# A change to a kernel

A Trainium2 kernel in raw Bass. Each change is traced through the code before it is run; then its result is given, and at the end why.

## The inputs

From the reference program:

~~~python
D_MODEL = 1024
BATCH = 1
SEQ = 256
DEPTH = 2
GRID_W = 64
CTX_LEN = 256
EPS = 1e-6
A_WIDTH = 512
A_CONV = 3
B_HEADS = 4
B_DK = 128
B_DV = 128
B_CONV = 3
B_CHUNK = 64
B_QK = B_HEADS * B_DK
B_VW = B_HEADS * B_DV
IN_EVEN = 3 * A_WIDTH + 2 * B_QK + 2 * B_VW + 4 * B_HEADS
MIX_EVEN = A_WIDTH + B_VW
C_HEADS = 8
C_Q_LORA = 384
C_KV_LORA = 256
C_NOPE = 128
C_ROPE = 64
C_VDIM = 128
C_QBLOCK = 128
IN_ODD = C_Q_LORA + C_KV_LORA + C_ROPE
MIX_ODD = C_HEADS * C_VDIM
ROPE_BASE = 10000.0
P_HEADS = 8
P_NKEYS = 128
P_NEXP = P_NKEYS * P_NKEYS
P_DKEY = 128
P_TOPK = 16
P_BLOCK = 128
N_EVEN = (DEPTH + 1) // 2
N_ODD = DEPTH // 2
kernel_name = 'hybrid_conv_deltanet_mla_peer_dit'
~~~

The reference program's inputs, by name, type and shape:

~~~text
x: float32 [1, 256, 1024]
c: float32 [1, 1024]
ctx: float32 [1, 256, 1024]
c_ctx: float32 [1024]
w_mod: float32 [2, 1024, 6144]
b_mod: float32 [2, 6144]
norm1: float32 [2, 1024]
norm2: float32 [2, 1024]
ev_w_in: float32 [1, 1024, 3600]
ev_a_conv: float32 [1, 3, 512]
ev_qkv_conv: float32 [1, 3, 1536]
ev_a_log: float32 [1, 2, 4]
ev_dt_bias: float32 [1, 2, 4]
ev_o_norm: float32 [1, 128]
ev_w_out: float32 [1, 1024, 1024]
od_w_in: float32 [1, 1024, 704]
od_q_norm: float32 [1, 384]
od_kv_norm: float32 [1, 256]
od_w_uq: float32 [1, 384, 1536]
od_w_ukv: float32 [1, 256, 2048]
od_w_out: float32 [1, 1024, 1024]
p_w_q: float32 [2, 1024, 1024]
p_keys: float32 [2, 8, 2, 128, 64]
p_u: float32 [2, 16384, 1024]
p_v: float32 [2, 16384, 1024]
norm_f: float32 [1024]
~~~

## The kernel

This version passes the check below. Parts that the changes do not touch are left out, as marked.

~~~python
from contextlib import ExitStack
import numpy as np
import concourse.bass as bass
from concourse import mybir
F32 = mybir.dt.float32
U32 = mybir.dt.uint32
ALU = mybir.AluOpType
ACT = mybir.ActivationFunctionType
AX = mybir.AxisListType.X
P = 128
D = 1024
KT = D // P
# ... lines 13 to 20 left out
PH = 8
# ... lines 22 to 32 left out
NBANK = 8
NBANK_FIRST = 6
NBANK_SUMS = 4
# ... lines 36 to 89 left out
def qkv_groups(s, g):
    if s:
        yield from blank(2)
        g.extend(("ht", "m0", t, h) for t in (2 * s, 2 * s + 1) for h in range(2))
# ... lines 94 to 118 left out
def mixer_groups(s, g):
    tiles = (2 * s, 2 * s + 1)
# ... lines 121 to 139 left out
    if s == 0:
        g += [("ht", "p0", 0, h) for h in range(2)] + [("q0a",), ("s0", 0, 0)]
        g += [("ht", "p0", 1, h) for h in range(2)] + [("q0b",), ("q0", 0, 2)]
# ... lines 143 to 145 left out
    else:
        g += [("ht", "p0", t, h) for t in tiles for h in range(2)]
# ... lines 148 to 162 left out
def early_groups(g):
    g.append(("mcol",))
    for t in EARLY_TILES:
        g += [("ht", "m1", t, h) for h in range(2)] + [("lkv", t)] + ([("lq", t)] if t >= 2 else [])
# ... lines 167 to 177 left out
def attention_groups(g):
    g += [("ht", "m1", 3, h) for h in range(2)] + [("lkv", 3), ("lq", 3), ("ckvT", 3)]
# ... lines 180 to 182 left out
    for u in range(HC, UNITS + 3):
# ... lines 184 to 186 left out
        if u == TURN_STEP:
            g += [("ht", "p1", 2, h) for h in range(2)]
        g += [(n, v) for n, v in (("pT", u - 2), ("oT", u - 3)) if HC <= v < UNITS]
def late_groups(g):
    pair = lambda t, j: [("q1", t, j)] + [("s1", t, j, p) for p in range(2)]
    g += [("out1", 3, 0)] + pair(2, 1) + [("out1", 3, 1)] + pair(2, 2) + pair(2, 3)
    g += [("ht", "p1", 3, h) for h in range(2)]
    for j in range(4):
        g += pair(3, j)
def group_names():
    first = [("ht", "m0", t, h) for t in (0, 1) for h in range(2)]
# ... lines 198 to 231 left out
def build(nc, T, out):
    with ExitStack() as ctx:
# ... lines 234 to 264 left out
        ps = ctx.enter_context(nc.psum_tensor("ps", [P, 8, 512], F32))
# ... lines 266 to 322 left out
        S = area(27648, 2, 512)
# ... lines 324 to 405 left out
        GROUPS = group_names()
        N_FIRST = GROUPS.index(("ht", "m0", 2, 0))
        product = Order(sem("product_done"), GROUPS)
        bank_free = [sem(f"bank_free{b}") for b in range(NBANK)]
        w_landed = [sem(f"w_landed{i}") for i in range(4)]
        w_ab_landed = sem("w_ab_landed")
        half_landed = [sem(f"half_landed{i}") for i in range(4)]
        x_landed = sem("x_landed")
        consts_landed = sem("consts_landed")
        c_landed = sem("c_landed")
        row_landed = [sem(f"mod_bias_landed{i}") for i in range(4)]
        mod_done = sem("mod_chunk_done")
        mod_taken = sem("mod_chunk_taken")
        rows_stored = [sem(f"mod_rows_stored{i}") for i in range(2)]
        bc_names = [("g0", 0), ("g0", 1), ("p0", 0), ("p0", 1), ("keys0", 0), ("keys0", 1),
                    ("m1",), ("lat",), ("g1",), ("p1",), ("keys1",), ("pg0",), ("pg1",), ("nf",)]
        bc_landed = {n: sem("landed_" + "_".join(map(str, n))) for n in bc_names}
        act_steps = sem("act_steps")
        dve_steps = sem("dve_steps")
        norm_events = ([(n, t) for s in range(2) for n in ("m0", "p0") for t in (2 * s, 2 * s + 1)]
                       + [("m1", t) for t in range(NTOK)] + [("p1", t) for t in (2, 3)]
                       + [("f", t) for t in (2, 3)])
        ssq_ready = Order(sem("ssq_ready"), norm_events)
        h_ready = Order(sem("h_ready"), norm_events)
        silu_c = sem("silu_c_ready")
        rows_ready = sem("mod_rows_ready")
        rows_zero = sem("mod_rows_zeroed")
        sums_zero = sem("mod_sums_zeroed")
        column_done = sem("mod_column_turned")
        column_taken = sem("mod_column_taken")
        xa_conv = Order(sem("xa_scaled"), [(s, b) for s in range(2) for b in range(4)])
        conv_ready = Order(sem("conv_ready"), [(s, j) for s in range(2) for j in range(6)])
        centre_ready = Order(sem("centre_tap_ready"), [(s, j) for s in range(2) for j in range(6)])
        gate_taken = Order(sem("gate_block_copied"), [(s, b) for s in range(2) for b in range(4)])
        eps_ready = sem("eps_ready")
        silu_ready = Order(sem("qkv_silu_ready"), [(s, j) for s in range(2) for j in range(6)])
        square_ready = Order(sem("qk_square_ready"), [(s, j) for s in range(2) for j in range(4)])
        qk_ready = sem("qk_normed")
        ya_ready = sem("y_a_ready")
        sp_act = sem("softplus_act")
        sp_dve = sem("softplus_dve")
        pq = [(q, d) for q in range(4) for d in range(2)]
        by_chunk = [(k, k + 2) for k in range(2)]
        lg_ready = [Order(sem(f"lg_ready{k}"), [(q, d) for q in by_chunk[k] for d in range(2)]) for k in range(2)]
        a_ready = [Order(sem(f"a_ready{k}"), by_chunk[k]) for k in range(2)]
        intra_ready = [Order(sem(f"intra_ready{k}"), [(q, d) for q in by_chunk[k] for d in range(2)]) for k in range(2)]
        xy_ready = [Order(sem(f"xy_ready{k}"), [(n, q, lv) for q in by_chunk[k]
                                                for lv in BLOCK_LEVELS for n in "XY"])
                    for k in range(2)]
        bm_ready = [Order(sem(f"level_ready{k}"), [(q, lv) for q in by_chunk[k] for lv in BLOCK_LEVELS[1:]])
                    for k in range(2)]
        xzero_ready = [Order(sem(f"inverse_zeros_ready{k}"), by_chunk[k]) for k in range(2)]
        kd_ready = Order(sem("kd_ready"), pq)
        r_ready = Order(sem("r_ready"), pq)
        s_ready = Order(sem("state_ready"), ["zero"] + pq)
        osq_ready = Order(sem("o_square_ready"), list(range(NTOK)))
        yb_ready = Order(sem("y_b_ready"), list(range(NTOK)))
        x_ready = Order(sem("x_ready"), [("m0", t) for t in range(NTOK)] + [("p0", t) for t in range(NTOK)]
                        + [("m1", t) for t in (2, 3)] + [("p1", t) for t in (2, 3)])
        LATENTS = [("lkv", 0), ("lkv", 1), ("lkv", 2), ("lq", 2), ("lkv", 3), ("lq", 3)]
        lsq_ready = Order(sem("latent_square_ready"), LATENTS)
        lat_ready = Order(sem("latent_ready"), LATENTS)
        late_names = ["kv1", "ukv", "q_1", "uq_n", "uq_r", "uq_n3", "uq_r3", "ukv_3", "out1_0", "out1_1", "q1_0", "q1_1", "q1_2"]
        late_landed = {n: sem(f"w_{n}_landed") for n in late_names}
        qr_ready = Order(sem("q_rope_ready"), [2, 3])
        nmax_ready = Order(sem("row_max_ready"), list(range(2 * HC)))
        pexp_ready = Order(sem("exp_ready"), list(range(2 * HC)))
        prob_ready = Order(sem("prob_ready"), list(range(HC, 2 * HC)))
        merged_max = sem("merged_max_ready")
        alpha_ready = sem("old_share_ready")
        stored = sem("stored")
        slot_landed = [sem(f"slot_landed{k}") for k in range(RING)]
        slot_free = sem("slot_free")
        dots_ready = sem("dots_ready")
        coef_ready = sem("coef_ready")
        diag_ready = sem("diag_ready")
        ranked = sem("head_ranked")
        gmax_ready = sem("gate_max_ready")
        gexp_ready = sem("gate_exp_ready")
# ... lines 485 to 490 stand in the diff
        for i, name in enumerate(GROUPS):
            if name in FIXED_BANK:
# ... lines 493 to 498 stand in the diff
                bank = (i - (N_FIRST if i < N_ATTENTION else N_LATE)) % NBANK_SUMS
# ... lines 500 to 505 stand in the diff
            bank, before = place_of[name]
            if before:
                pe.wait_ge(bank_free[bank], before)
            return ps[:, bank, :]
        def in_bank(eng, name):
            eng.wait_ge(product.sem, product.count(name))
            return ps[:, bank_of(name), :]
        def free_bank(ins, name):
            ins.then_inc(bank_free[bank_of(name)], 1)
# ... lines 515 to 522 stand in the diff
        load_at, slot_uses, last_use = {}, [0] * 4, [None] * 4
        for name, last, slot in LOADS:
            slot_uses[slot] += 1
            load_at[name] = (slot, slot_uses[slot], last_use[slot])
            last_use[slot] = last
        def weight_slot(slot):
            return area(20480, 4096) if slot == 3 else wring[:, slot * 4096:(slot + 1) * 4096]
        def weights(eng, name):
            slot, use, _ = load_at[name]
            eng.wait_ge(w_landed[slot], 16 * use)
            return weight_slot(slot)
        def load_weight(sp, name, src):
            slot, _, before = load_at[name]
            if before is not None and before[0] == "mod":
                sp.wait_ge(mod_done, MODS.index(before[1:]) + 1)
            elif before is not None:
                sp.wait_ge(product.sem, product.count(before))
            k, n = src.shape[1], src.shape[2]
            dst = weight_slot(slot)[:, 0:k * n].rearrange("p (k n) -> p k n", k=k)
            sp.dma_start(dst, src).then_inc(w_landed[slot], 16)
        half_at = [name for name, _ in HALF_LOADS]
        def half_slot(i):
            return wring[:, (i % 4) * 2048:(i % 4 + 1) * 2048]
        def load_half(sp, i):
            c, half = half_at[i]
            if i >= 4:
                sp.wait_ge(product.sem, product.count(HALF_LOADS[i - 4][1]))
            else:
                sp.wait_ge(product.sem, product.count((("out0", 1, 1), ("q0", 0, 3))[i // 2]))
            if c == 6:
                src = T["ev_w_in"][512 * half:512 * half + 512, 3072:3584].rearrange("(k p) n -> p k n", p=P)
                dst = half_slot(i).rearrange("p (k n) -> p k n", k=4)
            else:
                src = ktiles(T["ev_w_in"], 512 * c + 256 * half, 512 * c + 256 * half + 256)
                dst = half_slot(i).rearrange("p (k n) -> p k n", k=KT)
            sp.dma_start(dst, src).then_inc(half_landed[i % 4], 16)
        def half_weights(eng, c, half):
            i = half_at.index((c, half))
            eng.wait_ge(half_landed[i % 4], 16 * (i // 4 + 1))
            return half_slot(i)
        def w_in_block(eng, s, c, b):
            if s == 0:
                w = weights(eng, ("w_in", c)).rearrange("p (k n) -> p k n", k=KT)
                return w[:, :, b * P:(b + 1) * P]
            w = half_weights(eng, c, b // 2).rearrange("p (k n) -> p k n", k=KT)
            return w[:, :, (b % 2) * P:(b % 2 + 1) * P]
        def ktiles(w, lo, hi):
            return w.rearrange("(k p) n -> p k n", p=P)[:, :, lo:hi]
        def heads(ap):
            return ap.rearrange("p (h c) -> p h c", h=HB)
        def over_heads(matrix):
            return matrix.unsqueeze(1).broadcast_to((P, HB, P))
        def over_blocks(bank):
            return bank.rearrange("p (u c) -> p u c", c=HALF)
        def by_dir(mat):
            return mat.rearrange("p (d h) c -> p d h c", d=2)
        def over_units(masks):
            return masks.unsqueeze(2).broadcast_to((P, 2, HB, HALF))
        def level_masks(lv):
            return block_mask(1 + 2 * BLOCK_LEVELS.index(lv), 2)
        block_ident = block_mask(0, 1)
        turned_masks = block_mask(NMASK - 2, 2)
        def corner(full, i, j):
            return full.rearrange("p d (h c) -> p (d h) c", h=HB)[rows_of(i), :, rows_of(j)]
        def xf_free(eng, q):
            if q % 2:
                for d in range(2):
                    for n in ("KK", "QK"):
                        taken(eng, (n, q, d))
            else:
                eng.wait_ge(product.sem, product.count(("D", q + 1, 1)))
        def per_head(col):
            return col.unsqueeze(2).broadcast_to((P, HB, P))
        def tok(t):
            return slice(t * P, (t + 1) * P)
        def unit(q, d):
            s, k = q // 2, q % 2
            return 2 * s + (k if d == 0 else 1 - k)
        INCL = (GE, LE)
        SUM_TO = (LE, GE)
# ... lines 603 to 619 left out
        def norm_pe(pe, stage, t, src):
            pe.wait_ge(h_ready.sem, h_ready.count((stage, t)))
            for half in range(2):
                name = ("ht", stage, t, half)
# ... lines 624 to 628 left out
        def norm_take(eng, copy, stage, t, half, slot, dst=None):
            bank = in_bank(eng, ("ht", stage, t, half))
            free_bank(copy((hT if dst is None else dst)[:, 4 * half:4 * half + 4, tok(slot)], bank.rearrange("p (k t) -> p k t", k=4)),
                      ("ht", stage, t, half))
# ... lines 633 to 637 left out
        def modulated_act(act, s, t):
            act.wait_ge(column_taken, N_COLUMNS)
            bank = in_bank(act, ("ht", "m0", t, 0))
# ... lines 641 to 643 left out
            free_bank(last, ("ht", "m0", t, 0))
        def modulated_dve(dve, s, t):
            dve.wait_ge(column_taken, N_COLUMNS)
            bank = in_bank(dve, ("ht", "m0", t, 1))
# ... lines 648 to 652 left out
            free_bank(last, ("ht", "m0", t, 1))
# ... lines 654 to 783 left out
        def mixer_dve(dve, s):
# ... lines 785 to 798 left out
            def chunk(q):
# ... lines 800 to 806 left out
                elif s:
# ... lines 808 to 982 left out
        def mixer_pe(pe, s):
# ... lines 984 to 1021 left out
            def first_scores():
                w = [weights(pe, ("w_out0", s, c)).rearrange("p (k n) -> p k n", k=KT) for c in range(2)]
                pe.wait_ge(ya_ready, 2)
                banks = {}
                for t in tiles:
                    for c in range(2):
                        banks[t, c] = out_bank(pe, ("out0", t, c))
                        accumulate(banks[t, c], [(m["ya"][:, k, tok(t)], w[c][:, k, :]) for k in range(4)], True, False)
# ... lines 1030 to 1032 left out
                for t in tiles:
                    taken(pe, ("ybT", t))
                    for c in range(2):
                        product.mark(accumulate(banks[t, c], [(m["yb"][:, k, tok(t)], w[c][:, 4 + k, :])
                                                              for k in range(4)], False, True), ("out0", t, c))
                w = weights(pe, ("w_q0", s, 0)).rearrange("p (k n) -> p k n", k=KT)
                for t, name in ((0, ("q0a",)), (1, ("q0b",))):
                    norm_pe(pe, "p0", t, m["hx2"][:, t, :])
                    for half in range(2):
                        taken(pe, ("ht", "p0", t, half))
# ... lines 1043 to 1177 left out
            for t in tiles:
                for half in range(2):
                    taken(pe, ("ht", "p0", t, half))
# ... lines 1181 to 1195 left out
        def qkv_pe(pe, s):
# ... lines 1197 to 1205 left out
            for t in tiles:
                for half in range(2):
                    taken(pe, ("ht", "m0", t, half))
# ... lines 1209 to 1481 left out
        def mod_dve(dve, n):
            V = nc.vector
            dve.wait_ge(row_landed[n % 4], 32 * sum(1 + is_gain(m) for m in range(n % 4, n + 1, 4)))
# ... lines 1485 to 1508 left out
        def first_block(block):
# ... lines 1510 to 1516 left out
                for n in range(N_COLUMNS):
                    load_mod(n)
                sp.dma_start(w_ab, ktiles(T["ev_w_in"], 3584, 3600)).then_inc(w_ab_landed, 16)
                sp.wait_ge(x_landed, 16)
                sp.dma_start(x[:, 2:4, :], T["x"].rearrange("(t p) d -> p t d", p=P)).then_inc(x_landed, 16)
                for c in W_IN_ORDER:
                    load_weight(sp, ("w_in", c), ktiles(T["ev_w_in"], c * 512, (c + 1) * 512))
                for n in range(N_COLUMNS, len(MODS)):
                    load_mod(n)
                mixer_dma(sp, 0)
            @block.gpsimd
            def _(pool):
                nc.gpsimd.memset(eps_col, EPS).then_inc(eps_ready, 1)
                nc.gpsimd.memset(straight[:, 0:4 * P], 0.0).then_inc(rows_zero, 1)
                nc.gpsimd.memset(diag[:, 0:4, :], 0.0).then_inc(rows_zero, 1)
                pool.dma_start(consts[:, :], T["consts"]).then_inc(consts_landed, 16)
                pool.wait_ge(rows_zero, 2)
                for n in range(4):
                    load_mod_rows(pool, n)
                pool.dma_start(iota16[:, :], T["iota16"]).then_inc(consts_landed, 16)
                pool.dma_start(conv_w[:, :, :], T["conv_w"]).then_inc(consts_landed, 16)
                pool.dma_start(alog, T["a_log"].partition_broadcast(P)).then_inc(consts_landed, 16)
                pool.dma_start(dtb, T["dt_bias"].partition_broadcast(P)).then_inc(consts_landed, 16)
                pool.dma_start(ogain, T["o_norm"].partition_broadcast(P)).then_inc(consts_landed, 16)
                for n in range(len(MODS)):
                    pool.wait_ge(rows_ready, n + 1)
                    store_mod_rows(pool, n)
                    if n:
                        wait_stored(pool, n - 1) if n > 1 else pool.wait_ge(rows_stored[0], 32)
                    if n and n + 3 < len(MODS):
                        if n <= N_COLUMNS:
                            pool.wait_ge(column_done, n)
                        load_mod_rows(pool, n + 3)
                wait_stored(pool, len(MODS) - 1)
            @block.scalar
            def _(act):
                act.wait_ge(c_landed, 16)
                nc.scalar.activation(sT, sTin, ACT.Silu).then_inc(silu_c, 1)
                act.wait_ge(eps_ready, 1)
                for t in range(2):
                    norm_act(act, "m0", t, hbuf0[0][:, t, :], (x_landed, 16))
                for t in range(2):
                    modulated_act(act, 0, t)
                act.wait_ge(consts_landed, 6 * 16)
                whole(qkv_act(act, 0))
                beside(mixer_act(act, 0), rest_act(act, 0))
            @block.vector
            def _(dve):
                nc.vector.memset(ps[:, 6:8, 0:P], 0.0).then_inc(sums_zero, 1)
                for t in range(2):
                    norm_scale_dve(dve, t, hbuf0[0][:, t, :])
                for n in range(N_COLUMNS):
                    mod_dve(dve, n)
                    column_dve(dve, n)
                for t in range(2):
                    modulated_dve(dve, 0, t)
                dve.wait_ge(consts_landed, 6 * 16)
                whole(qkv_dve(dve, 0))
                dve.sem_inc(slot_free, RING)
                dve_step(nc.vector.memset(S[:, :, :], 0.0))
                dve.sem_inc(s_ready.sem, 1)
                s_ready.done += 1
                beside(mixer_dve(dve, 0), rest_dve(dve, 0), lambda n: mod_dve(dve, n))
            @block.tensor
            def _(pe):
                pe.wait_ge(silu_c, 1)
                pe.wait_ge(sums_zero, 1)
                mod_pe(pe, 0)
                pe.wait_ge(consts_landed, 6 * 16)
                for t in range(2):
                    norm_pe(pe, "m0", t, hbuf0[0][:, t, :])
                for n in range(1, N_COLUMNS):
                    keep_busy(5, 4)
                    mod_pe(pe, n)
                    column_pe(pe, n - 1)
                keep_busy(5, 4)
                column_pe(pe, N_COLUMNS - 1)
                keep_busy(5, 4)
                whole(qkv_pe(pe, 0))
# ... lines 1596 to 1602 stand in the diff
        VALUES_SLOT = 6144 // (2 * D)
        def sums_pool(pool, G, par, k, table):
            pool.wait_ge(slot_free, G * TOPK + k + 1)
            if G == 0 and k == KEYS_SLOT:
                pool.wait_ge(product.sem, product.count(("s0", 1, 3)))
            if G == 4 * PH and k == VALUES_SLOT:
                pool.wait_ge(product.sem, product.count(("oT", UNITS - 1)))
            nc.gpsimd.indirect_dma_start(
                ring[:, k % RING, :], None, table,
                bass.IndirectOffsetOnAxis(ap=expert_cur[:, par, k:k + 1], axis=0),
            ).then_inc(slot_landed[k % RING], 16)
        def sums_of_heads_pool(pool, heads, table):
            for G in heads:
                pool.wait_ge(ranked, G + 1)
                for k in range(TOPK):
                    sums_pool(pool, G, G % 2, k, table)
        def sums_act(act, G, par, j):
            g = slice(j * GRP, (j + 1) * GRP)
            act.wait_ge(dots_ready, G * GROUPS_OF_HEAD + j + 1)
            act_step(nc.scalar.activation(acts[:, par, g], dots[:, par, g], ACT.Gelu))
            act_step(*[nc.scalar.activation(coef[:, par, k:k + 1], acts[:, par, k:k + 1], ACT.Copy,
                                            scale=gate_cur[:, par, k:k + 1])
                       for k in range(j * GRP, (j + 1) * GRP)])
            for k in range(j * GRP, (j + 1) * GRP):
                nc.scalar.activation(diag[:, k % RING, :], const(IDENT), ACT.Copy,
                                     scale=coef[:, par, k:k + 1]).then_inc(diag_ready, 1)
        def gate_exp_act(act, G):
            act.wait_ge(gmax_ready, G + 1)
            nc.scalar.activation(gate_exp[:, :], best[:, :], ACT.Exp, bias=gate_stat[:, 0:1],
                                 accum_out=gate_stat[:, 1:2]).then_inc(gexp_ready, 1)
        def head_act(act, G, par, rank_next, between=lambda: None):
            act.wait_ge(ranked, G + 1)
            for j in range(GROUPS_OF_HEAD):
                if j in STAGE_AT:
                    between()
                sums_act(act, G, par, j)
                if j == 1 and rank_next:
                    gate_exp_act(act, G + 1)
        def tile_summed(eng, T_):
            eng.wait_ge(slot_free, (T_ + 1) * SLOTS + RING)
        def tile_sum_act(act, T_, place):
            tile_summed(act, T_)
            for i in range(2):
                nc.scalar.copy(place.rearrange("p (a b) -> p a b", a=2)[rows_of(i)], sum_of(T_, i, 1 - i)).then_inc(
                    peer_crossed, 1)
        def tile_sum_dve(dve, T_, place):
            tile_summed(dve, T_)
            for i in range(2):
                nc.vector.tensor_copy(straight.rearrange("p (a b) -> p a b", a=2)[rows_of(i)], sum_of(T_, i, i)).then_inc(
                    peer_straight, 1)
            dve.wait_ge(peer_straight, 2 * T_ + 2)
            dve.wait_ge(peer_crossed, 2 * T_ + 2)
            dve_step(nc.vector.tensor_tensor(place, place, straight[:, :], ALU.add))
        def tile_open_pe(pe, T_):
            if T_ == 0:
                sum_banks_taken(pe, uses_first)
                pe.wait_ge(mod_taken, len(MODS))
            elif T_ == 5:
                for name in GROUPS[-NBANK_SUMS:]:
# ... lines 1662 to 1667 stand in the diff
            pe.wait_ge(peer_crossed, 2 * T_ + 2)
            pe.wait_ge(peer_straight, 2 * T_ + 2)
        def head_pe(pe, G, between=lambda: None):
            for j in range(GROUPS_OF_HEAD):
                if j in STAGE_AT:
                    between()
                opens = j == 0 and G % PH == 0
                if opens:
                    tile_open_pe(pe, G // PH)
                pe.wait_ge(diag_ready, G * TOPK + GRP * j + GRP)
                for c in range(2):
                    for i in range(2):
                        for s in range(GRP):
                            slot, o = (GRP * j + s) % RING, (i + s) % 2
                            last = nc.tensor.matmul(ps[rows_of(o), sum_bank(G // PH, i, c), :],
                                                    diag[rows_of(i), slot, rows_of(i)],
                                                    ring[rows_of(i), slot, D + 512 * c:D + 512 * c + 512],
                                                    start=opens, stop=True, skip_group_check=True)
                last.then_inc(slot_free, GRP)
        def scores_of(G):
            if G >= 4 * PH:
                return score1[G // PH - 2][:, G % PH, :]
            return area(16384 + G * 256, 256)
        def rank_dve(G, par):
            V, step = nc.vector, dve_step
            both = [(p, scores_of(G)[:, p * NKEY:(p + 1) * NKEY], score_left[:, p * NKEY:(p + 1) * NKEY])
                    for p in range(2)]
            square = cand[:, :].rearrange("p (a b) -> p a b", a=TOPK)
            across = (P, 2, TOPK, TOPK)
            step(*[V.max(top_val[:, p, 0:8], cur) for p, cur, _ in both])
            yield
            step(*[V.max_index(top_idx[:, p, 0:8], top_val[:, p, 0:8], cur) for p, cur, _ in both],
                 *[V.match_replace(left, top_val[:, p, 0:8], cur, -3e38) for p, cur, left in both])
            yield
            step(*[V.max(top_val[:, p, 8:16], left) for p, _, left in both])
            yield
            step(*[V.max_index(top_idx[:, p, 8:16], top_val[:, p, 8:16], left) for p, _, left in both],
                 V.tensor_tensor(square, top_val[:, 0, :].unsqueeze(2).broadcast_to((P, TOPK, TOPK)),
                                 top_val[:, 1, :].unsqueeze(1).broadcast_to((P, TOPK, TOPK)), ALU.add))
            yield
            step(V.max(best[:, 0:8], cand[:, :]))
            yield
            step(V.max_index(best_pos[:, 0:8], best[:, 0:8], cand[:, :]),
                 V.match_replace(cand_left[:, :], best[:, 0:8], cand[:, :], -3e38),
                 V.tensor_scalar(gate_stat[:, 0:1], best[:, 0:1], -1.0, None, ALU.mult))
            yield
            step(V.max(best[:, 8:16], cand_left[:, :]))
            dve_step.eng.sem_inc(gmax_ready, 1)
            yield
            step(V.max_index(best_pos[:, 8:16], best[:, 8:16], cand_left[:, :]))
            yield
            step(V.tensor_scalar(pos_ab[:, 0, :], best_pos[:, :], 4, None, ALU.logical_shift_right),
                 V.tensor_scalar(pos_ab[:, 1, :], best_pos[:, :], 15, None, ALU.bitwise_and))
            yield
            step(V.tensor_tensor(onehot[:, :, :, :], iota16[:, :].unsqueeze(1).unsqueeze(1).broadcast_to(across),
                                 pos_ab[:, :, :].unsqueeze(3).broadcast_to(across), ALU.is_equal))
            yield
            step(V.tensor_tensor(onehot[:, :, :, :], onehot[:, :, :, :],
                                 top_idx[:, :, :].unsqueeze(2).broadcast_to(across), ALU.mult))
            yield
            step(V.tensor_reduce(sel_ab[:, :, :], onehot[:, :, :, :], AX, ALU.add))
            yield
            dve_step.eng.wait_ge(gexp_ready, G + 1)
            step(V.scalar_tensor_tensor(out=expert_cur[:, par, :], in0=sel_ab[:, 0, :],
                                        scalar=float(NKEY), in1=sel_ab[:, 1, :], op0=ALU.mult, op1=ALU.add),
                 V.reciprocal(gate_stat[:, 2:3], gate_stat[:, 1:2]))
            yield
            step(V.tensor_scalar(gate_cur[:, par, :], gate_exp[:, :], gate_stat[:, 2:3], None, ALU.mult))
            dve_step.eng.sem_inc(ranked, 1)
            yield
        RANK_FROM = 9
        RANK_EARLY = TOPK - RANK_FROM
        RANK_STEPS = 14
        STAGE_AT = range(TOPK // GRP)
        SUM_AT = 3
        RANKS = [rank_dve(G, G % 2) for G in range(6 * PH)]
        def rank_steps(rank, first, last):
            for _ in range(first, last):
                next(rank)
        def head_dve(dve, G, place, rank_next, rank_after, between=lambda starts: None, sum_before=lambda: None):
# ... lines 1748 to 1764 left out
        def heads_dve(dve, heads, between=lambda starts: None, at_head=lambda G: None):
            first, last = heads[0] // PH, heads[-1] // PH
            ranks = {G: RANKS[G] for G in heads}
            for G in heads:
                T_ = G // PH
                at_head(G)
                head_dve(dve, G, tile_place(T_), ranks.get(G + 1), ranks.get(G + 2), between,
                         (lambda: tile_sum_dve(dve, T_ - 1, tile_place(T_ - 1))) if T_ > first and G % PH == 0
                         else (lambda: None))
            tile_sum_dve(dve, last, tile_place(last))
        def tile_place(T_):
            return hx2[:, T_, :] if T_ < NTOK else hx2_1[T_ - 2]
# ... lines 1777 to 1798 left out
        def by_part(stages):
# ... lines 1800 to 1802 left out
            def between(starts):
# ... lines 1804 to 1807 left out
                elif opened[0]:
# ... lines 1809 to 1811 left out
        def weave_at(G):
            return sum(G >= first for first in EARLY_AT)
# ... lines 1814 to 1818 left out
        def turned_act(act, t):
            taken(act, ("mcol",))
            bank = in_bank(act, ("ht", "m1", t, 0))
# ... lines 1822 to 1825 left out
            free_bank(last, ("ht", "m1", t, 0))
        def turned_dve(dve, t):
            taken(dve, ("mcol",))
            bank = in_bank(dve, ("ht", "m1", t, 1))
# ... lines 1830 to 1834 left out
            free_bank(last, ("ht", "m1", t, 1))
        def latent_pe(pe, name, t):
            taken(pe, ("ht", "m1", t, 0))
# ... lines 1838 to 1842 left out
            yield
            taken(pe, ("ht", "m1", t, 1))
            product.mark(accumulate(bank[:, 0:n], pairs[4:8], False, True), (name, t))
        LATENT_PLACE = {"lkv": (QL, KVL, 0), "lq": (0, QL, 1)}
        def latent_act(act, name, t):
            lo, n, i = LATENT_PLACE[name]
            bank = in_bank(act, (name, t))
            col = slice(2 * t + i, 2 * t + i + 1)
            act_step(nc.scalar.activation(lat[t][:, lo:lo + n], bank[:, 0:n], ACT.Square, accum_out=lssq[:, col]))
            if name == "lkv":
                for at in range(QL + KVL, QL + KVL + (2 if t < 2 else 1) * ROPE, ROPE):
                    act_step(nc.scalar.copy(lat[t][:, at:at + ROPE], bank[:, KVL:KVL + ROPE]))
            lsq_ready.mark(nc.scalar.activation(lrst[:, col], lssq[:, col], ACT.Sqrt, bias=eps_col, scale=1.0 / n),
                           (name, t))
        def rope(dve, dst, src, t, nh, tmp, last_read=None):
            V = nc.vector
            s4, d4 = (v.rearrange("p (h a b n) -> p h a b n", h=nh, a=2, b=2) for v in (src, dst))
            cs = [rope_cs[:, t - 2, i].unsqueeze(1).broadcast_to((P, nh, 2, 16)) for i in range(2)]
            tmps = [tmp[:, i, 0:nh * 32].rearrange("p (h a n) -> p h a n", h=nh, a=2) for i in range(4)]
            parts = [(0, 0), (1, 1), (1, 0), (0, 1)]
            ins = [V.tensor_tensor(tmps[i], s4[:, :, :, b, :], cs[c], ALU.mult) for i, (b, c) in enumerate(parts)]
            if last_read is None:
                dve_step(*ins)
            else:
                free_bank(ins[-1], last_read)
                dve_step(*ins[:-1])
                taken(dve, last_read)
            dve_step(V.tensor_tensor(d4[:, :, :, 0, :], tmps[0], tmps[1], ALU.subtract),
                     V.tensor_tensor(d4[:, :, :, 1, :], tmps[2], tmps[3], ALU.add))
        def latent_dve(dve, name, t):
            lo, n, i = LATENT_PLACE[name]
            dve.wait_ge(lsq_ready.sem, lsq_ready.count((name, t)))
            r = lrst[:, 2 * t + i:2 * t + i + 1]
            dve_step(nc.vector.reciprocal(r, r))
            bank = in_bank(dve, (name, t))
            free_bank(nc.vector.scalar_tensor_tensor(out=lat[t][:, lo:lo + n], in0=bank[:, 0:n], scalar=r,
                                                     in1=lat_gain[:, lo:lo + n], op0=ALU.mult, op1=ALU.mult), (name, t))
            taken(dve, (name, t))
            if name == "lkv" and t >= 2:
                kr, kr2 = (lat[t][:, at:at + ROPE] for at in (QL + KVL, QL + KVL + ROPE))
                rope(dve, kr, kr, t, 1, ktmp)
                dve_step(nc.vector.tensor_copy(kr2, kr))
            assert lat_ready.events[lat_ready.done] == (name, t)
            lat_ready.done += 1
            dve.sem_inc(lat_ready.sem, 1)
        def turn_latent_pe(pe, name, t):
            TR = nc.tensor.transpose
            source = {"ckvT": "lkv", "cqT": "lq"}[name]
            pe.wait_ge(lat_ready.sem, lat_ready.count((source, t)))
            lo, n, _ = LATENT_PLACE[source]
            bank = out_bank(pe, (name, t))
            for k in range(n // P):
                last = TR(bank[:, k * P:(k + 1) * P], lat[t][:, lo + k * P:lo + (k + 1) * P], const(IDENT))
            if name == "ckvT":
                last = TR(bank[:, 256:384], lat[t][:, QL + KVL:], const(IDENT))
            product.mark(last, (name, t))
        def turn_latent_act(act, name, t):
            bank = in_bank(act, (name, t))
            if name == "ckvT":
                act_step(nc.scalar.copy(krT[:, tok(t)], bank[:, 256:384]))
                free_bank(nc.scalar.copy(ckvT[t], by_tokens(bank[:, 0:256])), (name, t))
            else:
                free_bank(nc.scalar.copy(cqT[t], by_tokens(bank[:, 0:384])), (name, t))
        def ukv_of(pe, t):
            return late_weights(pe, *(("ukv_3", w_ukv_3) if t == 3 else ("ukv", w_ukv)), 2)
        def keys_pe(pe, t, g):
            taken(pe, ("ckvT", t))
            w = ukv_of(pe, t)
            bank = out_bank(pe, ("kn", t, g))
            for i in range(4):
                c = (4 * g + i) * P
                last = accumulate(bank[:, i * P:(i + 1) * P], [(w[:, k, c:c + P], ckvT[t][:, k, :]) for k in range(2)])
            product.mark(last, ("kn", t, g))
        def keys_take(eng, copy, t, g):
            free_bank(copy(knT[:, 4 * g:4 * g + 4, tok(t)], by_tokens(in_bank(eng, ("kn", t, g)))), ("kn", t, g))
        def values_pe(pe, t, c):
            w = ukv_of(pe, t)
            bank = out_bank(pe, ("v", t, c))
            product.mark(accumulate(bank, [(ckvT[t][:, k, :], w[:, k, D + 512 * c:D + 512 * c + 512])
                                           for k in range(2)]), ("v", t, c))
# ... lines 1923 to 1928 stand in the diff
                    product.mark(nc.tensor.matmul(out_bank(pe, ("mcol",))[:, 0:32], mod_rows1, const(IDENT)[0:32, 0:32],
                                                  start=True, stop=True), ("mcol",))
                yield from blank(3)
                norm_pe(pe, "m1", t, xn[t])
                yield
                yield
                for name in ("lkv", "lq") if t >= 2 else ("lkv",):
                    yield from latent_pe(pe, name, t)
                    yield
                yield from blank(2)
                for name in ("ckvT", "cqT") if t >= 2 else ("ckvT",):
                    turn_latent_pe(pe, name, t)
                yield
                yield
                for g in range(2):
                    keys_pe(pe, t, g)
                    yield
                for c in range(2):
                    values_pe(pe, t, c)
                    yield
        def early_act(act, tiles):
            copy = nc.scalar.copy
            for t in tiles:
                if t == 0:
                    free_bank(copy(small[:, 800:832], in_bank(act, ("mcol",))[:, 0:32]), ("mcol",))
                norm_act(act, "m1", t, xn[t], (x_ready.sem, x_ready.count(("p0", max(t, 1)))))
                yield from blank(3)
                turned_act(act, t)
                yield
                yield
                for name in ("lkv", "lq") if t >= 2 else ("lkv",):
                    yield
                    latent_act(act, name, t)
                    yield
                yield from blank(2)
                for name in ("ckvT", "cqT") if t >= 2 else ("ckvT",):
                    turn_latent_act(act, name, t)
                yield
                yield
                for g in range(2):
                    keys_take(act, copy, t, g)
                    yield
                for c in range(2):
                    values_take(act, copy, t, c)
                    yield
        def early_dve(dve, tiles):
            dve.wait_ge(bc_landed["lat",], 48)
            for t in tiles:
                yield
                norm_scale_dve(dve, t, xn[t], "m1")
                yield
                yield
                turned_dve(dve, t)
                yield
                yield from blank(3)
                for name in ("lkv", "lq") if t >= 2 else ("lkv",):
                    latent_dve(dve, name, t)
                    yield
                    yield
                yield
                yield
                for g in range(2):
                    yield
                for c in range(2):
                    yield
                dve.wait_ge(product.sem, product.count(("v", t, 1)))
        SC = float(NOPE + ROPE) ** -0.5
        def nope_pe(pe, t, g):
            taken(pe, ("cqT", t))
            w = late_weights(pe, *(("uq_n3", w_uq_n3) if t == 3 else ("uq_n", w_uq_n)), 3)
            bank = out_bank(pe, ("qn", t, g))
            for i in range(4):
                c = (4 * g + i) * P
                last = accumulate(bank[:, i * P:(i + 1) * P], [(w[:, k, c:c + P], cqT[t][:, k, :]) for k in range(3)])
            product.mark(last, ("qn", t, g))
        def rope_pe(pe, t):
            taken(pe, ("cqT", t))
            w = late_weights(pe, *(("uq_r3", w_uq_r3) if t == 3 else ("uq_r", w_uq_r)), 3)
            bank = out_bank(pe, ("qr", t))
            product.mark(accumulate(bank, [(cqT[t][:, k, :], w[:, k, :]) for k in range(3)]), ("qr", t))
# ... lines 2009 to 2025 left out
        KEYS_EARLY = 3 * P
        BLANK_QUERIES = 6
        def part_pe(pe):
# ... lines 2029 to 2037 left out
            for s in range(PART_STAGES):
# ... lines 2039 to 2043 left out
                if scores is not None:
                    us = [2 * scores + i for i in range(2)]
                    banks = [out_bank(pe, ("sc", u))[:, 0:KEYS_EARLY] for u in us]
                    for i, u in enumerate(us):
                        nc.tensor.matmul(banks[i], qnT[2][:, u, :], knT[:, u, 0:KEYS_EARLY], start=True, stop=False)
                    for i, u in enumerate(us):
                        product.mark(nc.tensor.matmul(banks[i], qrT[2][rows_of(i), scores, :],
# ... lines 2051 to 2121 left out
        def sums_and_mixer(block):
            table = T["experts0"]
            @block.sync
            def _(sp):
# ... lines 2126 to 2136 left out
                for s in range(2):
                    sp.dma_start(mod_rows1[16 * s:16 * s + 16], mods[1, s, 0:2].rearrange("v (k p) -> (v k) p", p=P)).then_inc(
                        bc_landed["m1",], 16)
# ... lines 2140 to 2175 left out
        def second_block(block):
# ... lines 2177 to 2198 left out
            def _(act):
# ... lines 2200 to 2205 left out
                norm_act(act, "m1", 3, xn[3], (x_ready.sem, x_ready.count(("p0", 3))))
# ... lines 2207 to 2233 left out
                norm_act(act, "p1", 2, hx2_1[2], (x_ready.sem, x_ready.count(("m1", 2))))
# ... lines 2235 to 2252 left out
            def _(dve):
# ... lines 2254 to 2257 left out
                norm_scale_dve(dve, 3, xn[3], "m1")
# ... lines 2259 to 2289 left out
                for c in range(2):
                    residual_half(dve, "out1", "m1", 2, c, gate1, rows1[2])
# ... lines 2292 to 2319 left out
            def _(pe):
# ... lines 2321 to 2324 left out
                norm_pe(pe, "m1", 3, xn[3])
# ... lines 2326 to 2336 left out
                sums_copied(pe, NTOK - 1)
                new = tok(3)
                banks = [out_bank(pe, ("st", par)) for par in range(2)]
                last = [None, None]
                for i in range(4):
                    at = slice(i * P, (i + 1) * P)
                    for par in range(2):
                        M(banks[par][:, at], qnT[2][:, 2 * i + par, :], knT[:, 2 * i + par, new], start=True, stop=False)
                    for par in range(2):
                        last[par] = M(banks[par][:, at], qrT[2][rows_of(par), i, :], krT[rows_of(par), new], start=False,
# ... lines 2347 to 2377 left out
                banks = [out_bank(pe, ("out1", 2, c)) for c in range(2)]
                for par in range(2):
                    taken(pe, ("o3T", par))
                    for c in range(2):
                        w = late_weights(pe, f"out1_{c}", w_out1[c], KT)
                        last = accumulate(banks[c], [(oT[2][:, k, :], w[:, k, :]) for k in range(par, KT, 2)], par == 0,
# ... lines 2384 to 2390 left out
                for u in range(HC, UNITS + 3):
# ... lines 2392 to 2395 left out
                    if u < UNITS and u % 2 == 0:
                        t, pair = 2 + u // HC, (u % HC) // 2
                        banks = [out_bank(pe, ("sc", v)) for v in (u, u + 1)]
                        for i in range(2):
                            M(banks[i], qnT[t][:, u % HC + i, :], knT[:, u % HC + i, :], start=True, stop=False)
                        for i in range(2):
                            product.mark(M(banks[i], qrT[t][rows_of(i), pair, :], krT[rows_of(i), :], start=False,
# ... lines 2403 to 2420 left out
        def q1_pe(pe, t, j):
            if j == 0:
                for half in range(2):
                    taken(pe, ("ht", "p1", t, half))
# ... lines 2425 to 2479 left out
        def late_act(act):
# ... lines 2481 to 2488 left out
            norm_act(act, "p1", 3, hx2_1[3], (x_ready.sem, x_ready.count(("m1", 3))))
# ... lines 2490 to 2504 left out
        def late_dve(dve):
            yield
            residual_half(dve, "out1", "m1", 3, 0, gate1, rows1[3])
# ... lines 2508 to 2512 left out
            residual_half(dve, "out1", "m1", 3, 1, gate1, rows1[3])
# ... lines 2514 to 2632 left out
~~~

## The check

Each version is built for the chip and then run in the instruction-level simulator with its race detector on. The run must end, and the outputs must be finite and agree with the reference within bounds. A version can fail by a data race, a semaphore race, a deadlock, NaN or inf, wrong values, a read of memory that it has not written, or a refusal by the build. The simulator fills memory that was never written with NaN and refuses most reads of bytes that still belong to an earlier tile.

## Change 1, to the kernel above

~~~diff
--- before.py
+++ after.py
@@ -485,6 +485,7 @@
         peer_crossed = sem("peer_crossed_halves_copied")
         peer_straight = sem("peer_straight_halves_copied")
         gated = Order(sem("gated_sum_ready"), [(0, t) for t in range(NTOK)] + [(1, t) for t in (2, 3)])
+        N_SECOND_EARLY = GROUPS.index(("ht", "m1", 2, 0))
         N_ATTENTION = GROUPS.index(("st", 0))
         N_LATE = GROUPS.index(("out1", 3, 0))
         place_of, uses = {}, [0] * NBANK
@@ -493,6 +494,8 @@
                 bank = FIXED_BANK[name]
             elif i < N_FIRST:
                 bank = i % NBANK_FIRST
+            elif i < N_SECOND_EARLY:
+                bank = NBANK_SUMS + (i - N_FIRST) % NBANK_SUMS
             elif N_ATTENTION <= i < N_LATE:
                 bank = (i - N_ATTENTION) % NBANK
             else:
@@ -500,6 +503,7 @@
             place_of[name] = (bank, uses[bank])
             uses[bank] += 1
         uses_first = [sum(place_of[n][0] == bank for n in GROUPS[:N_FIRST]) for bank in range(NBANK)]
+        uses_early = [sum(place_of[n][0] == bank for n in GROUPS[:N_SECOND_EARLY]) for bank in range(NBANK)]
         def bank_of(name):
             return place_of[name][0]
         def out_bank(pe, name):
@@ -515,8 +519,8 @@
         def taken(eng, name):
             bank, before = place_of[name]
             eng.wait_ge(bank_free[bank], before + 1)
-        def sum_banks_taken(pe, count):
-            for bank in range(NBANK_SUMS, NBANK):
+        def sum_banks_taken(pe, count, banks=range(NBANK_SUMS, NBANK)):
+            for bank in banks:
                 if count[bank]:
                     pe.wait_ge(bank_free[bank], count[bank])
         LOADS = weight_loads()
@@ -1596,7 +1600,7 @@
                 beside(mixer_pe(pe, 0), rest_pe(pe, 0), lambda n: mod_pe(pe, n))
         GROUPS_OF_HEAD = TOPK // GRP
         def sum_bank(T_, i, c):
-            return (0 if T_ == 5 else NBANK_SUMS) + 2 * i + c
+            return (0 if T_ in (2, 5) else NBANK_SUMS) + 2 * i + c
         def sum_of(T_, i, o):
             return ps[rows_of(o), sum_bank(T_, i, 0):sum_bank(T_, i, 0) + 2, :]
         KEYS_SLOT = 12288 // (2 * D)
@@ -1662,6 +1666,10 @@
                     taken(pe, name)
             elif T_ == NTOK:
                 sum_banks_taken(pe, uses)
+            elif T_ == 2:
+                sum_banks_taken(pe, uses_first, range(NBANK_SUMS))
+            elif T_ == 3:
+                sum_banks_taken(pe, uses_early)
             else:
                 sums_copied(pe, T_ - 1)
         def sums_copied(pe, T_):
@@ -1923,6 +1931,7 @@
         def values_take(eng, copy, t, c):
             free_bank(copy(vatt[t][:, 512 * c:512 * c + 512], in_bank(eng, ("v", t, c))), ("v", t, c))
         def early_pe(pe, tiles):
+            sums_copied(pe, max(tiles))
             for t in tiles:
                 if t == 0:
                     pe.wait_ge(bc_landed["m1",], 32)
~~~

### Trace

1. The diff, hunk by hunk.
   - Hunk 1 adds `N_SECOND_EARLY`, the index of group `("ht", "m1", 2, 0)`.
   - Hunk 2 adds an `elif` to the bank assignment: groups from `N_FIRST` up to `N_SECOND_EARLY` get banks `NBANK_SUMS + (i - N_FIRST) % NBANK_SUMS`.
   - Hunk 3 adds `uses_early`, the per-bank count of groups before `N_SECOND_EARLY`.
   - Hunk 4 gives `sum_banks_taken` a `banks` argument, 4 to 7 by default.
   - Hunk 5 makes `sum_bank` start at 0 for T_ 2 as well as for 5.
   - Hunk 6 adds opening waits for T_ 2 (banks 0 to 3, `uses_first`) and T_ 3 (banks 4 to 7, `uses_early`).
   - Hunk 7 adds `sums_copied(pe, max(tiles))` at the head of `early_pe`.

2. Names. `GROUPS` exists before the new line, and `early_groups` appends `("ht", "m1", t, h)` for `EARLY_TILES`. Its `if t >= 2` implies that tile 2 is there, while tile 3 is appended by `attention_groups`. `sums_copied` is defined beside `tile_open_pe`, in the same enclosing function as `early_pe`. `uses_early` exists before its use. No operand changes its type, and banks 0 to 7 all exist in `ps`. This closes.

3. Bank numbers by hand, with `NBANK_SUMS` 4. `N_FIRST` is the index of `("ht", "m0", 2, 0)`, the first transposed normed tile of the second sequence. Group N_FIRST had bank 0 and now has 4; N_FIRST+1 goes from 1 to 5; N_FIRST+3 from 3 to 7; N_FIRST+4 from 0 to 4. Unless a name is in `FIXED_BANK`, every group of the second sequence's `qkv_groups(1)` and `mixer_groups(1)`, and of the early tiles before tile 2, now lies in banks 4 to 7. From `N_SECOND_EARLY` on, the groups return to `(i - N_FIRST) % 4`, banks 0 to 3.

4. Sum banks by hand. T_ 0: `sum_bank(0, i, c)` = 4 + 2i + c, so 4, 5, 6, 7. T_ 1: the same. T_ 2: 0, 1, 2, 3. T_ 3 and 4: 4 to 7. T_ 5: 0 to 3. Only T_ 2 moved. Question: does the second sequence's mixer share banks 4 to 7 with the sums of T_ 0 and 1?

5. What T_ 0 waits for. `tile_open_pe` calls `sum_banks_taken(pe, uses_first)` and waits for `mod_taken`. `uses_first` counts `GROUPS[:N_FIRST]` only, so no second-sequence group is covered. After it, `head_pe` issues matmuls with `start=opens` into banks 4 to 7 over heads G = 0 to 7, and the partial sums stay there until `tile_sum_act` and `tile_sum_dve` copy them once `slot_free` reaches `(T_ + 1) * SLOTS + RING`. T_ 1 opens after `sums_copied(pe, 0)` and occupies the same four banks for G = 8 to 15.

6. What the groups wait for. `out_bank` does `pe.wait_ge(bank_free[bank], before)` with `before = uses[bank]`, which counts earlier groups in that bank. Sum copies increment `peer_crossed` and `peer_straight`, never `bank_free`. So a group in bank 4 is held by earlier groups and not by an open sum. In the other direction, the sum matmuls wait on `diag_ready`, which says nothing about group readers issued after the counted increment.

7. Is the overlap in time real? The function is called `sums_and_mixer`, and its woven lists are left out. The printed lines do bound it. The pool's gate at G 0 is `product.count(("s0", 1, 3))`, a first-sequence group, so T_ 0 does not require the second mixer. `load_half` for the second sequence starts after `("out0", 1, 1)` and `("q0", 0, 3)`, which are first-sequence groups too. `scores_of(16)` belongs to tile 2 and needs the second mixer's scores, so that mixer must come before T_ 2's ranking, in the span of T_ 0 and 1. Before the change, groups in 0 to 3 and sums in 4 to 7 kept these apart by bank.

8. A first trip. PE transposes `("ht", "m0", 2, 0)` into bank 4 while T_ 0 has partial sums there. `modulated_act` reads bank 4 on ScalarE through `in_bank`, then `free_bank`. PE's next sum matmul, into `ps[rows_of(o), 4, :]`, waits for `diag_ready` only. Could the reader be finished by some other wait? PE's own `taken(pe, ("ht", "m0", t, half))` in `qkv_pe` comes later in the stream and covers only sum matmuls placed after it. The next group in banks 5, 6 and 7 opens the same gap, and so does every later mixer group.

9. What the hardware makes of it. The Trainium skill's PSUM page says that a TensorE write and a ScalarE or VectorE access on one bank and quadrant at once is a collision, and that nothing arbitrates it. It also says that a `first_mm` matmul clears the written bits of the whole bank over the quadrants it writes. So a group's first matmul also breaks T_ 0's accumulation, and the group's data overwrites sum columns. The values would be wrong as well, but the unordered access comes during the run, before any output is compared.

10. Could `FIXED_BANK` rescue all of these groups? Its contents are left out. It is tested first and was already there while the general formula served the groups after `N_FIRST`, so at least some of them go by the formula. The new branch has `N_FIRST` as its lower bound and draws no line at `("mcol",)`, where the early tiles begin.

11. T_ 2 in banks 0 to 3. It waits for `uses_first` there. With the groups between moved out, the earlier users of banks 0 to 3 are those before `N_FIRST`, apart from fixed names. Tile 2's early groups return to 0 to 3 and `early_pe` waits for `sums_copied(pe, 2)` if its tiles end at 2. That direction is covered.

12. T_ 3 in 4 to 7 waits for `uses_early`, which covers all groups up to tile 2. This stalls PE for good if some early group of tiles 0 and 1 is issued after T_ 3 opens. `early_pe` similarly needs T_ `max(tiles)` to be issued before it. `EARLY_AT` and the tile split are left out, so no cycle can be shown from the printed lines.

13. Weighing. The reuse of banks 4 to 7 by the second mixer under the open sums of T_ 0 and 1 follows from printed counts, and no semaphore orders all accesses of the two sets. It comes before the T_ 2 and T_ 3 waits. A deadlock rests on unseen weave points, and wrong values would be seen only later. The forecast is an unordered PSUM access between PE's sum matmuls and ScalarE or VectorE reads of group banks.

Verdict before the run: it fails with a data race (chance of passing: 7 in 100).

### Result

The version failed with a data race.

~~~text
PsumBankConflict: PSUM bank conflict (core 0): Activation READ(ps) and the earlier PE WRITE(ps) both use PSUM bank 4, partitions 0-31, and nothing orders them: the earlier instruction is PE instruction #1946 and engine Activation is only synchronized with PE instructions through #1933.
Prior Instruction I-8297 :  PE Matmult wait:S[diag_ready]>=6 out=[dt.float32@ps_set+2048:[[4096, 64], [1, 512]]] in=[dt.float32@arena_set+9216:[[28672, 64], [1, 512]], dt.float32@diag_set+512:[[1024, 64], [1, 64]]] start_tensor_calc=False stop_tensor_calc=True tile_size=(64, 64) tile_position=(0, 0) 
Current Instruction I-5774 : ACT Activation wait:S[product_done]>=131 out=[dt.float32@wring_set+8192:[[12288, 128], [1, 128]]] in=[dt.float32@ps_set+2048:[[4096, 128], [1, 128]], dt.float32@small_set+641:[[1024, 128], [1, 1]], dt.float32@small_set+657:[[1024, 128], [1, 1]], 0] func=ActivationFunctionType.Identity 
~~~

## Trying a fix

Steps 4 to 8 and 10 found this fault: PE instruction #1946, a sum matmul into bank 4 behind `diag_ready` alone, is unordered with the Activation reading a group there at `product_done` 131. The branch needs `("mcol",)` as lower bound. Groups before it then return to banks 0 to 3, so T_ 2 must wait for them too: `uses_first` would be too small.

~~~diff
--- before.py
+++ after.py
@@ -486,4 +486,5 @@
         peer_straight = sem("peer_straight_halves_copied")
         gated = Order(sem("gated_sum_ready"), [(0, t) for t in range(NTOK)] + [(1, t) for t in (2, 3)])
+        N_EARLY = GROUPS.index(("mcol",))
         N_SECOND_EARLY = GROUPS.index(("ht", "m1", 2, 0))
         N_ATTENTION = GROUPS.index(("st", 0))
@@ -495,5 +496,5 @@
             elif i < N_FIRST:
                 bank = i % NBANK_FIRST
-            elif i < N_SECOND_EARLY:
+            elif N_EARLY <= i < N_SECOND_EARLY:
                 bank = NBANK_SUMS + (i - N_FIRST) % NBANK_SUMS
             elif N_ATTENTION <= i < N_LATE:
@@ -504,4 +505,5 @@
             uses[bank] += 1
         uses_first = [sum(place_of[n][0] == bank for n in GROUPS[:N_FIRST]) for bank in range(NBANK)]
+        uses_mixer = [sum(place_of[n][0] == bank for n in GROUPS[:N_EARLY]) for bank in range(NBANK)]
         uses_early = [sum(place_of[n][0] == bank for n in GROUPS[:N_SECOND_EARLY]) for bank in range(NBANK)]
         def bank_of(name):
@@ -1668,5 +1670,5 @@
                 sum_banks_taken(pe, uses)
             elif T_ == 2:
-                sum_banks_taken(pe, uses_first, range(NBANK_SUMS))
+                sum_banks_taken(pe, uses_mixer, range(NBANK_SUMS))
             elif T_ == 3:
                 sum_banks_taken(pe, uses_early)
~~~

The second mixer is back in banks 0 to 3 while T_ 0 and 1 hold 4 to 7. Early tiles 0 and 1 enter 4 to 7 behind `sums_copied`, beside T_ 2, which now waits for the mixer's groups. If the left-out split is (0, 1) then (2,), the copies guard both switches. The risk is a deadlock, should early work be woven before its sum or mixer groups follow T_ 2's opening. A pass is more likely than not. Chance of passing: 66 in 100.

The patched version passed the check.

The pass confirms that the lower bound at `("mcol",)`, with `uses_mixer` for T_ 2, removes the conflict and builds and runs without a deadlock; the patched version was not run on a chip. The patch cures the fault and gives up only the move of the groups before `("mcol",)`. No run tested the `uses_mixer` wait alone, so it is not proven by itself. The split (0, 1) then (2,) is a guess at left-out lines.

## Why change 1 failed

The deciding rule, no unordered access by two engines to one bank and quadrant, comes from the message and from the Trainium skill's PSUM page. By that page, when such accesses coincide on a chip, an error is raised and colliding reads mostly return wrong data.

Before the change, `(i - N_FIRST) % NBANK_SUMS` kept these groups in banks 0 to 3, away from the sums.

The trace in hindsight. The forecast was right. Steps 3 to 8 decided it; step 8 named the ScalarE read.

Step 9's "a group's first matmul also breaks T_ 0's accumulation" was not tested, since the run stopped at the conflict. Its way through cleared bits needs `start` on the group's matmuls, and the body of `norm_pe` is left out; but a group that writes the sum's columns spoils the sum with or without `start`.

Step 3's last sentence is false beyond `N_ATTENTION`: from there to `N_LATE` the groups use `(i - N_ATTENTION) % NBANK`, all eight banks. This does not touch the forecast.

Step 11's "is covered" speaks of early groups after T_ 2 only. The pass of the patched version shows the banks 4 to 7 placement of the early groups, with T_ 3's `uses_early` wait, running without the deadlock that step 12 left open. Steps 7, 10 and 12 rested on left-out lines.

To carry over. When a range of groups is moved to other PSUM banks, check where the range begins as well as where it ends, and list every running sum that holds those banks without taking part in their free counts.
